# A change to a kernel

A Trainium2 kernel in raw Bass. Each change is traced through the code before it is run; then its result is given, and at the end why.

## The inputs

From the reference program:

~~~python
D_MODEL = 1024
BATCH = 1
SEQ = 256
DEPTH = 2
CTX_LEN = 256
GRID_W = 64
N_MIXERS = 2
N_MOD = 9
D_FF = 2816
S5_GROUP = 16
S5_GROUPS = D_MODEL // S5_GROUP
S5_STATE = 64
GDN_HEADS = 8
GDN_DK = D_MODEL // GDN_HEADS
GDN_DV = D_MODEL // GDN_HEADS
GDN_CONV = 5
GDN_CHUNK = 64
EPS = 1e-6
N_LAYERS_A = (DEPTH + 1) // 2
N_LAYERS_B = DEPTH // 2
kernel_name = "hybrid_s5_gdn_macaron_prefix_dit"
~~~

The reference program's inputs, by name, type and shape:

~~~text
x: float32 [1, 256, 1024]
c: float32 [1, 1024]
ctx: float32 [1, 256, 1024]
c_ctx: float32 [1024]
mod_w: float32 [2, 1024, 9216]
mod_b: float32 [2, 9216]
norm_g: float32 [2, 3, 1024]
ffn_w13: float32 [2, 2, 1024, 5632]
ffn_w2: float32 [2, 2, 2816, 1024]
s5_a_re: float32 [1, 2, 64, 64]
s5_a_im: float32 [1, 2, 64, 64]
s5_log_dt: float32 [1, 2, 64]
s5_b_re: float32 [1, 2, 64, 64, 16]
s5_b_im: float32 [1, 2, 64, 64, 16]
s5_c_re: float32 [1, 2, 64, 16, 64]
s5_c_im: float32 [1, 2, 64, 16, 64]
s5_d: float32 [1, 1024]
s5_glu_w: float32 [1, 1024, 2048]
s5_glu_b: float32 [1, 2048]
gdn_w_in: float32 [1, 1024, 4128]
gdn_conv_w: float32 [1, 5, 3072]
gdn_a_log: float32 [1, 2, 8]
gdn_dt_bias: float32 [1, 2, 8]
gdn_norm_g: float32 [1, 128]
gdn_w_out: float32 [1, 1024, 1024]
final_g: float32 [1024]
~~~

## The kernel

This version passes the check below. Parts that the changes do not touch are left out, as marked.

~~~python
from contextlib import ExitStack
import numpy as np
import concourse.bass as bass
from concourse import mybir
F32 = mybir.dt.float32
F32R = mybir.dt.float32r
ACT = mybir.ActivationFunctionType
ALU = mybir.AluOpType
P = 128
D = 1024
KT = D // P
CTX = 256
# ... lines 13 to 25 left out
C16 = 16
# ... lines 27 to 31 left out
S5_PARTS = [(0, 2), (2, KT)]
ZW = 2 * L - 1
# ... lines 34 to 39 stand in the diff
PHASES = [*ffn_phases(0), ("glu", KT, BLK), *ffn_phases(1), *ffn_phases(2), ("gdn", 2 * H, BLK), ("wo", KT // 2, BLK),
          *ffn_phases(3)]
# ... lines 42 to 55 left out
for _g in range(MG):
    MODS_DONE.append((MODS_DONE[-1] if _g else 1) + 1 + sum(vector_kind(v)[2] > 0 for v in (2 * _g, 2 * _g + 1)))
def mods_done(layer, n, kind):
    return MODS_DONE[(NMOD * layer + 3 * n + kind) // 2]
PE_GROUPS = 4
# ... lines 61 to 67 stand in the diff
X_UPDATES = [len(PARTS) * KT // 2 if k == "ffn" else KT // 2 for _, _, _, k in NORMS]
X_BEFORE = [sum(X_UPDATES[:m]) for m in range(len(NORMS) + 1)]
# ... lines 70 to 73 left out
SLOT_KIND = "".join(n[4] * b for n, b, _ in PHASES if n[:2] == "f0")
# ... lines 75 to 78 left out
def program(nc, A, out):
    ctx = ExitStack()
    with ctx:
# ... lines 82 to 85 left out
        def sb(name, shape, dt=F32, stack=None):
            return (stack or ctx).enter_context(nc.sbuf_tensor(name, shape, dt))
        x = sb("x", [P, KT, T])
        raw = sb("raw", [P, 2, BLK])
# ... lines 90 to 95 stand in the diff
        ng = sb("ng", [P, 2, 3, KT])
        fg = sb("fg", [P, KT])
# ... lines 98 to 106 left out
        gwa = sb("gwa", [P, KT, 4 * H])
        gwah = sb("gwah", [P, KT, 4 * H], F32R)
        gwal = sb("gwal", [P, KT, 4 * H], F32R)
        cvec = sb("cvec", [P, KT, 32])
        PS = ctx.enter_context(nc.psum_tensor("PS", [P, 8, 512], F32))
        def const(name):
            return consts[:, CONSTS.index(name), :]
# ... lines 114 to 165 left out
        def mm3_pair(pe, dsts, slot, cs, xh, xl, first, last):
            for part_, moving in enumerate((xh, xl, xh)):
# ... lines 168 to 171 left out
        def load_halves(sp, name, s, use, blk):
            for half in range(2):
                c = slice(HALF * half, min(HALF * half + HALF, COLS[name]))
                sp.wait_ge(wlo_ready[half][s], 1 + use)
                sp.dma_start(raw[:, s, c], blk[:, c]).then_inc(raw_in[half][s], 16)
        def load_blocks(sp, name, first=0, end=None):
            with sp.Fori(first, COUNT[name] // 2 if end is None else end) as i:
# ... lines 179 to 183 left out
        def split_hi(act, s, use):
            act.wait_ge(blk_done[s], 1 + use)
            for half in range(2):
                c = slice(HALF * half, HALF * half + HALF)
                act.wait_ge(raw_in[half][s], 16 * use + 16)
                act.activation(whi[:, s, c], raw[:, s, c], ACT.Copy).then_inc(whi_ready[half][s], 1)
        def split_lo(dve, s, use):
            for half in range(2):
                c = slice(HALF * half, HALF * half + HALF)
# ... lines 193 to 195 left out
        def blocks(eng, name, split, work, written_out=None):
            n, u0 = COUNT[name] // 2, BASE[name] // 2
            whole = n - (BASE[name] + COUNT[name] == BLOCKS)
            def one(i):
# ... lines 200 to 203 left out
            loop(eng, whole, written_out, one)
# ... lines 205 to 210 left out
        def cols(w):
            return slice(CTX * w, CTX * w + CTX)
# ... lines 213 to 238 left out
        def shift_act(act, m):
# ... lines 240 to 242 left out
            with act.Fori(0, KT) as k:
                for j, w in enumerate(halves(c0)):
# ... lines 245 to 251 left out
        def norm_pe(pe, m):
# ... lines 253 to 257 left out
            pe.matmul(dst, const("mean"), tmp[:, KT - 1, c0:T], start=False, stop=True).then_inc(ss_ready, 1)
        def squares_pool(pool, m):
# ... lines 260 to 271 left out
            with pool.Fori(0, KT // 2 - 1) as i:
                for q in range(2):
# ... lines 274 to 276 left out
                    pool.tensor_tensor(std[:, c0:T], std[:, c0:T], rstd[:, c0:T], ALU.add).then_inc(sum_step, 1)
                    pool.wait_ge(sum_step, SUM_STEPS * m + 4 * i + 2 * q + 3)
        def norm_dve(dve, m):
# ... lines 280 to 296 left out
            def low_part(k):
                for j, w in enumerate(hs):
# ... lines 299 to 301 left out
                    dve.scalar_tensor_tensor(
                        out=part(hl, k, w, turned), in0=part(tmp, k, w, False),
                        scalar=mods[:, layer, bass.ds(3 * n * KT + k, 1), w:w + 1].rearrange("p a b -> p (a b)"),
                        in1=part(hh, k, w, turned).bitcast(F32), op0=ALU.add, op1=ALU.subtract).then_inc(norm_done, 1)
# ... lines 306 to 486 left out
        def mods_rows(act, g, bank):
            act.wait_ge(mod_used[MS - 1], 1 + KT // MS * (g + 1))
            act.wait_ge(mod_turned, g)
            act.activation(rows[:, :], PS[:, bank, :], ACT.Copy).then_inc(mod_rows, 1)
# ... lines 491 to 515 left out
        def mods_take(dve, g):
# ... lines 517 to 519 left out
            dve.tensor_tensor(vector, PS[:, 6, 0:32].rearrange("p (a w) -> p a w", w=2),
                              bias.unsqueeze(2).to_broadcast([P, 16, 2]), ALU.add).then_inc(mods_ready, 1)
            dve.wait_ge(mods_ready, (MODS_DONE[g - 1] if g else 1) + 1)
            mods_derived(dve, g)
        def mods_derived(dve, g):
            vector = mods[:, :, :, :].rearrange("p l a w -> p (l a) w")[:, 16 * g:16 * g + 16, :]
            for h_ in range(2):
                layer, n, kind = vector_kind(2 * g + h_)
                one = vector[:, KT * h_:KT * h_ + KT, :]
                if kind == 1:
                    dve.scalar_tensor_tensor(out=gs[:, layer, n, :, :], in0=one, scalar=1.0,
                                             in1=ng[:, layer, n, :].unsqueeze(2).to_broadcast([P, KT, 2]),
                                             op0=ALU.add, op1=ALU.mult).then_inc(mods_ready, 1)
                elif kind == 2:
                    dve.tensor_scalar(hg[:, layer, n, :, :], one, 1.0 if n == 1 else 0.5, None, ALU.mult).then_inc(mods_ready, 1)
# ... lines 535 to 627 left out
        TABLE_AT = [6 + 3 * b for b in range(NB5)]
        def col(i):
            return v[:, i, :]
        def prep_act(act):
            act.wait_ge(s5_par, 16)
            act.activation(col(DT), s5p[:, 2, :], ACT.Exp).then_inc(v_act, 1)
            act.wait_ge(v_step, 1)
            act.activation(col(MAG), col(ER), ACT.Exp).then_inc(v_act, 1)
            act.activation(m8[:, :], col(ER), ACT.Exp, scale=float(L)).then_inc(v_act, 1)
            act.wait_ge(v_step, PREP_ANGLE)
            act.activation(col(SN), col(RR), ACT.Sin).then_inc(v_act, 1)
            act.activation(col(SH), col(RR), ACT.Sin, scale=0.5).then_inc(v_act, 1)
# ... lines 640 to 779 left out
        def zs_dve(dve, b):
            bank = after_next_slot(TABLE_AT[b] + 3)[0]
# ... lines 782 to 785 left out
            step_dve(dve, dve.scalar_tensor_tensor(out=zs[:, L - 1, :], in0=const("m16")[:, 0:C16], scalar=sd[:, b:b + 1],
                                                   in1=zs[:, L - 1, :], op0=ALU.mult, op1=ALU.add))
# ... lines 788 to 833 left out
        def tables_pe(pe, j):
            for b in range(NB5):
                for r in range(2):
                    if j == TABLE_AT[b] + 2 + 2 * r:
                        banks = after_next_slot(j)
# ... lines 839 to 855 left out
        def z_pe(pe, b, bank):
            pe.wait_ge(bx_ready, 2 * b + 2)
            pe.wait_ge(cx_ready, 2 * b + 2)
            for pr in range(GPB):
                for d in range(2):
                    for r in range(2):
# ... lines 862 to 864 left out
                        last = pe.matmul(PS[32 * pr:32 * pr + 32, bank, at:at + P], bz[:, gd, r, :], lag,
                                         start=d == 0 and r == 0, stop=True, skip_group_check=True,
                                         tile_position=(0, 32 * pr))
            last.then_inc(z_ready, 1)
        def tables_act(act, j):
            for b in range(NB5):
                for r in range(2):
                    if j == TABLE_AT[b] + 2 + 2 * r:
                        banks = after_next_slot(j)
# ... lines 874 to 899 left out
        def load_y(sp, b):
            sp.dma_start(cxS[:, b % 2, :, :, :, :].rearrange("p r g n c -> p r (g n c)"), cxd[b].rearrange("r p g n c -> p r (g n c)")).then_inc(y5_in[b % 2], 16)
            for st in range(L):
                src = bass.AP(zd.tensor, zd.offset + b * P * ZW * C16 + (L - 1 - st) * C16,
                              [[ZW * C16, C16], [C16 * ZW * C16, 8], [1, P]])
                sp.dma_start(mS[C16 * st:C16 * st + C16, b % 2, :, :], src).then_inc(y5_in[b % 2], 16)
# ... lines 906 to 908 left out
        def s5_sp(sp):
# ... lines 910 to 913 left out
            for part_, (k0, k1) in enumerate(S5_PARTS):
# ... lines 915 to 919 left out
                for st in range(L):
                    src = bass.AP(hd.tensor, hd.offset + k0 * P * T + st * NK, [[T, C16], [C16 * T, 8 * (k1 - k0)], [1, NK]])
                    sp.dma_start(U[C16 * st:C16 * st + C16, 8 * k0:8 * k1, :], src).then_inc(u_in[part_], 16)
# ... lines 923 to 939 left out
        def s5_pe(pe):
# ... lines 941 to 954 left out
            def outputs(c):
# ... lines 956 to 967 left out
                for pr in range(GPB):
                    for d in range(2):
                        for r in range(2):
                            for g2 in range(2):
                                states = slice(64 * g2, 64 * g2 + 64)
# ... lines 973 to 982 left out
        def s5_dve(dve):
# ... lines 984 to 988 left out
            for b in range(NB5):
# ... lines 990 to 998 left out
                step(dve.tensor_tensor(wre, ta[:, :, :], tb[:, :, :], ALU.add))
# ... lines 1000 to 1008 left out
                for r in range(2):
                    last = dve.tensor_tensor_scan(gr[:, r, :], mult, wr[:, r, :], 0.0, ALU.mult, ALU.add)
# ... lines 1011 to 1015 left out
            def glu(i, s):
                dt = 2 * i + s
                dve.wait_ge(sig_ready[s], i + 1)
                dve.scalar_tensor_tensor(out=gt[:, s, :], in0=PS[:, s, :], scalar=glub[:, 0, bass.ds(dt, 1)],
                                         in1=gt[:, s, :], op0=ALU.add, op1=ALU.mult).then_inc(glu_ready[s], 1)
                dve.wait_ge(glu_ready[s], 1 + i + 1)
                for w in range(2):
                    xv = x[:, bass.ds(dt, 1), cols(w)].rearrange("p a (k s) -> p (a s) k", s=L)
                    last = dve.scalar_tensor_tensor(
                        out=xv, in0=gt[:, s, :].rearrange("p (s k) -> p s k", s=L)[:, :, KC * w:KC * w + KC],
                        scalar=hg[:, 0, 1, bass.ds(dt, 1), w:w + 1].rearrange("p a b -> p (a b)"), in1=xv,
                        op0=ALU.mult, op1=ALU.add)
                last.then_inc(x_ready[s], 1)
            blocks(dve, "glu", split_lo, glu)
        def s5_pool(pool):
# ... lines 1031 to 1035 left out
            for b in range(NB5):
# ... lines 1037 to 1043 left out
                for a, c, e, f, dst, op in ((gre, ec, gim, es, hre, ALU.subtract), (gre, es, gim, ec, him, ALU.add)):
# ... lines 1045 to 1052 left out
        def s5_act(act):
# ... lines 1054 to 1056 left out
            def high_part(k):
                act.wait_ge(gelu_ready, k + 1)
                act.activation(hh[:, k, :], hS[:, k, :, :].rearrange("p s c -> p (s c)"), ACT.Copy).then_inc(zh_ready, 1)
            def decays(b):
                if b >= 2:
                    act.wait_ge(g_ready, 2 * (b - 1))
                act.activation(mlS[:, b % 2, :, 1:NK], m8[:, 8 * b:8 * b + 8].unsqueeze(2).to_broadcast([P, 8, NK - 1]), ACT.Copy)\
# ... lines 1064 to 1067 left out
            for b in range(NB5):
# ... lines 1069 to 1074 left out
                act.activation(Yt[:, b % 2, :, :].rearrange("p (r g) k -> p r g k", g=2), y, ACT.Copy).then_inc(Yt_ready, 1)
                act.wait_ge(Yt_ready, b + 1)
                for st in range(L):
                    dst = bass.AP(yd.tensor, yd.offset + b * P * T + st * NK, [[T, C16], [C16 * T, 8], [1, NK]])
                    act.dma_start(dst, Yt[C16 * st:C16 * st + C16, b % 2, :, :]).then_inc(y_out[b % 2], 16)
# ... lines 1080 to 1093 left out
            blocks(act, "glu", split_hi, gate)
        def glu_pe(pe):
            with pe.Fori(0, KT // 2) as i:
# ... lines 1097 to 1107 left out
        gst = ExitStack()
# ... lines 1109 to 1121 left out
        zo = std[:, 0:LAT]
        DTm = sb("DTm", [P, 2, NCH, CH], F32, gst)
# ... lines 1124 to 1134 stand in the diff
        vn = sb("vn", [P, 2, CH], F32, gst)
        o1 = sb("o1", [P, 2, CH], F32, gst)
# ... lines 1137 to 1139 left out
        vec = sb("vec", [P, 6, NCH, 2, H], F32, gst)
        hv = sb("hv", [P, 6, NCH, 2], F32, gst)
        gw = sb("gw", [P, 10, NCH, 2 * H], F32, gst)
        etv = sb("etv", [P, NCH, 2], F32, gst)
        oss = sb("oss", [P, 4], F32, gst)
        convw = sb("convw", [P, H, 3, 5], F32, gst)
        gpar = sb("gpar", [P, 2, 2 * H], F32, gst)
        gng = sb("gng", [P, 1], F32, gst)
        yh = sb("yh", [P, H + 1, LAT], F32R, gst)
        yl = sb("yl", [P, H + 1, LAT], F32R, gst)
        gst.close()
# ... lines 1151 to 1157 stand in the diff
        gp_in = sem("gp_in")
        gstep = sem("gstep")
# ... lines 1160 to 1164 left out
        def need(eng, name, h, n):
            eng.wait_ge(gs_[name], PER[name] * h + n + (name in ("yt", "yl", "zc", "osum")))
        def told(ins, name):
            ins.then_inc(gs_[name], 1)
        ORDER = [(0, 1, 2, 3), (1, 0, 3, 2)]
        ACT_ROUNDS = [0, 1, 2, 4, 6, 8]
        def gates_pe(pe):
# ... lines 1172 to 1181 left out
            for c in range(NCH):
                for d in range(2):
                    at_ = 128 + 16 * c + 8 * d
                    pe.matmul(PS[:, 7, at_:at_ + 8], const(f"tri{d}"), vec[:, GG, c, d, :], start=True, stop=True)
                last = pe.matmul(PS[:, 7, 192 + 16 * c:208 + 16 * c], const("one"), vec[:, GG, c, :, :].rearrange("p a b -> p (a b)"),
                                 start=True, stop=True)
            last.then_inc(gate_mm, 1)
        def gates_act(act):
            raw_ba = PS[:, 7, 0:128].rearrange("p (c j) -> p c j", j=32)
            act.wait_ge(gp_in, 16 * 4)
            act.activation(gwah[:, :, :], gwa[:, :, :], ACT.Copy).then_inc(gba_ready, 1)
# ... lines 1193 to 1204 left out
        def gates_dve(dve):
# ... lines 1206 to 1211 left out
            dtb = gpar[:, 1, :].unsqueeze(1).to_broadcast([P, NCH, 2 * H])
            ea = gpar[:, 0, :].unsqueeze(1).to_broadcast([P, NCH, 2 * H])
# ... lines 1214 to 1217 left out
            step(dve.tensor_tensor(a, raw_ba[:, :, 16:32], dtb, ALU.add))
            step(dve.scalar_tensor_tensor(out=na, in0=a, scalar=-1.0, in1=a, op0=ALU.mult, op1=ALU.min))
            dve.wait_ge(gact, 3)
            step(dve.tensor_scalar(u, e, 1.0, None, ALU.add))
            step(dve.tensor_scalar(q, u, -1.0, None, ALU.add))
# ... lines 1223 to 1226 left out
            step(dve.tensor_tensor(q, q, ln, ALU.add))
            step(dve.scalar_tensor_tensor(out=q, in0=a, scalar=0.0, in1=q, op0=ALU.max, op1=ALU.add))
# ... lines 1229 to 1237 left out
                                   vec[:, BETA, :, :, :].rearrange("p c d h -> p c (d h)"), -1.0, None, ALU.mult))
            dve.wait_ge(gact, 7)
# ... lines 1240 to 1245 stand in the diff
                for k in range(KT):
                    if k == KT // 2:
# ... lines 1248 to 1253 left out
        def gdn_pe(pe):
# ... lines 1255 to 1257 left out
            def turn_output(h):
                need(pe, "on", h, 1)
                for c in range(2):
                    last = pe.transpose(PS[:, 0, c * CH:(c + 1) * CH], on[:, c, :], const("eye"))
                told(last, "oT")
            def head(h, ends):
                pe.wait_ge(gs_["osum"], 1 + h)
                need(pe, "square", h, 1)
                told(pe.matmul(PS[:, 4, :], const("one"), sqk[:, :], start=True, stop=True), "sumsq")
                need(pe, "square", h, 2)
                told(pe.matmul(PS[:, 5, 0:LAT], const("one"), sqq[:, :], start=True, stop=True), "sumsq")
                need(pe, "hv", h, 1)
                for d in range(2):
                    for c in range(NCH):
                        last = pe.matmul(PS[:, 6 + d, c * CH:(c + 1) * CH], hv[:, GG, c, d:d + 1].to_broadcast([P, CH]),
                                         const(f"tri{d}"), start=True, stop=True)
# ... lines 1274 to 1279 left out
                for c in range(NCH):
                    last = pe.transpose(PS[:, 4, c * CH:(c + 1) * CH], kn[:, c, :], const("eye"))
# ... lines 1282 to 1290 left out
                for c in range(NCH):
                    last = pe.transpose(PS[:, 5, c * CH:(c + 1) * CH], vf[:, c * CH:(c + 1) * CH], const("eye"))
# ... lines 1293 to 1296 left out
                    last = pe.matmul(PS[:, 2, c * CH:(c + 1) * CH], kn[:, 2 + c, :], qn[:, c, :], start=True, stop=True)
                told(last, "gram")
# ... lines 1299 to 1306 stand in the diff
                need(pe, "vt", h, 1)
                need(pe, "kd", h, 2)
                for rnd in range(10):
                    for d in range(2):
                        banks = ((1, 3, 6), (4, 5, 7))[d]
                        if rnd == 0:
                            need(pe, "b0", h, 2 * d + 2)
                            need(pe, "nn", h, d + 1)
                            need(pe, "x0", h, d + 1)
                        else:
# ... lines 1317 to 1340 stand in the diff
                        c = ORDER[d][j]
                        if j:
# ... lines 1343 to 1348 left out
                            told(last, "RS")
                    for d in range(2):
                        c = ORDER[d][j]
                        if j:
                            need(pe, "r2", h, 2 * (j - 1) + d + 1)
# ... lines 1354 to 1361 stand in the diff
                        if j == 0 and d == 0:
                            need(pe, "yt", h, 1)
                        if c >= 2:
                            last = pe.matmul(PS[:, (0, 2)[d], CH:2 * CH], at[:, d, c - 2, :], vn[:, d, :], start=True, stop=True)
                        if j < NCH - 1:
                            last = pe.matmul(PS[:, (0, 2)[d], 0:CH], kd[:, d, c, :], vn[:, d, :], start=True, stop=True)
                        told(last, "KV")
            with pe.Fori(0, H - 1) as h:
                head(h, False)
            head(H - 1, True)
            pe.wait_ge(gs_["osum"], 1 + H)
            turn_output(H)
            need(pe, "yl", H, 1)
            with pe.Fori(0, COUNT["wo"] // 2) as i:
# ... lines 1376 to 1384 left out
        def gdn_act(act):
            u0 = BASE["gdn"] // 2
            def take(h):
                act.wait_ge(blk_done[0], 1 + u0 + h + 1)
                for bank, t in ((0, pk), (1, pv)):
                    told(act.activation(t[:, :, 2:CTX + 2], PS[:, bank, :].rearrange("p (a t) -> p a t", a=2), ACT.Copy), "pc")
                act.wait_ge(blk_done[1], 1 + u0 + h + 1)
                told(act.activation(pq[:, :, 2:LAT + 2], PS[:, 2:3, 0:LAT], ACT.Copy), "pc")
                act.wait_ge(gs_["zc"], 1 + h)
                told(act.activation(zn[:, :], PS[:, 3, 0:LAT], ACT.Silu), "zg")
            def shape(h):
                for j, t in enumerate((ck, cv, cq)):
# ... lines 1397 to 1414 left out
            def head(h, ends):
                output_squares(h)
                if not ends:
                    split_hi(act, 1, u0 + h + 1)
                need(act, "sumsq", h, 1)
                told(act.activation(sqk[:, :], PS[:, 4, :], ACT.Sqrt, bias=epst[:, 0:1]), "root")
                need(act, "sumsq", h, 2)
                told(act.activation(sqq[:, :], PS[:, 5, 0:LAT], ACT.Sqrt, bias=epst[:, 0:1]), "root")
                output_root(h)
                for d in range(2):
                    need(act, "dmin", h, d + 1)
                    told(act.activation(DTm[:, d, :, :], DTm[:, d, :, :], ACT.Exp), "dexp")
                if not ends:
                    split_hi(act, 0, u0 + h + 2)
                    take(h + 1)
                need(act, "vT", h, 1)
# ... lines 1431 to 1444 stand in the diff
                for j in range(2, NCH):
                    for d in range(2):
                        c = ORDER[d][j]
                        need(act, "RS", h, 2 * (j - 1) + d + 1)
                        if j == 3:
                            need(act, "oo", h, d + 1)
                        told(act.activation(o1[:, d, :], PS[:, 6 + d, 0:CH], ACT.Copy, scale=hv[:, EG, c, d:d + 1]), "o1")
            with act.Fori(0, H - 1) as h:
                head(h, False)
            head(H - 1, True)
            output_squares(H)
            output_root(H)
            blocks(act, "wo", split_hi, lambda i, s: None)
        def gdn_dve(dve):
            u0 = BASE["gdn"] // 2
            def conv_steps(h):
                for n, (src, dst, which) in enumerate(((pk, ck, 1), (pv, cv, 2), (pq, cq, 0))):
                    for tap in range(5):
                        yield n, tap, src, dst, convw[:, bass.ds(h, 1), which, tap:tap + 1].rearrange("p a b -> p (a b)")
            def conv(h, n, tap, src, dst, w):
# ... lines 1465 to 1468 left out
                else:
                    need(dve, "conv", h, 5 * n + tap)
                    told(dve.scalar_tensor_tensor(out=dst[:, :, :], in0=win, scalar=w, in1=dst[:, :, :], op0=ALU.mult, op1=ALU.add), "conv")
            split_lo(dve, 1, u0)
            split_lo(dve, 0, u0 + 1)
            for t in (pk, pv, pq):
# ... lines 1475 to 1480 stand in the diff
                conv(0, *one)
# ... lines 1482 to 1494 left out
            def head(h, ends):
                dve.tensor_copy(hv[:, :, :, :].rearrange("p a c d -> p (a c d)").unsqueeze(2),
                                vec[:, :, :, :, bass.ds(h, 1)].rearrange("p a c d h -> p (a c d) h"))
                told(dve.tensor_copy(etv[:, :, :].rearrange("p c d -> p (c d)").unsqueeze(2),
                                     gw[:, 9, :, :].rearrange("p c (d h) -> p (c d) h", h=H)[:, :, bass.ds(h, 1)]), "hv")
# ... lines 1500 to 1522 left out
                for d in range(2):
                    told(dve.tensor_tensor(kd[:, d, :, :], PS[:, 4, :].rearrange("p (c t) -> p c t", c=NCH),
                                           hv[:, EK, :, d:d + 1].to_broadcast([P, NCH, CH]), ALU.mult), "kd")
                need(dve, "gram", h, 1)
                for d in range(2):
                    need(dve, "mask", h, 3 * d + 3)
# ... lines 1529 to 1537 stand in the diff
                output_gated(h)
                ahead = [] if ends else list(conv_steps(h + 1))
                for rnd in range(10):
                    for d in range(2):
                        banks = ((1, 3, 6), (4, 5, 7))[d]
# ... lines 1543 to 1557 stand in the diff
                for j in range(NCH):
                    for d in range(2):
                        c = ORDER[d][j]
                        if j:
                            need(dve, "RS", h, 2 * (j - 1) + d + 1)
                            dve.scalar_tensor_tensor(out=r2[:, d, :], in0=PS[:, (1, 4)[d], 0:CH], scalar=hv[:, EG, c, d:d + 1],
                                                     in1=vt[:, c, :], op0=ALU.mult, op1=ALU.subtract).then_inc(gs_["r2"], 1)
                    for d in range(2):
                        c = ORDER[d][j]
                        need(dve, "TV", h, 2 * j + d + 1)
                        beta = hv[:, NBETA if j else BETA, c, d:d + 1]
                        told(dve.tensor_scalar(vn[:, d, :], PS[:, (3, 5)[d], 0:CH], beta, None, ALU.mult), "vn")
                    for d in range(2):
# ... lines 1571 to 1573 left out
                            told(dve.tensor_copy(S[:, d, :], PS[:, (0, 2)[d], 0:CH]), "S")
                        elif j < NCH - 1:
                            told(dve.scalar_tensor_tensor(out=S[:, d, :], in0=S[:, d, :], scalar=etv[:, c, d:d + 1],
                                                          in1=PS[:, (0, 2)[d], 0:CH], op0=ALU.mult, op1=ALU.add), "S")
                        if c >= 2:
                            need(dve, "o1", h, 2 * (j - 2) + d + 1)
                            told(dve.tensor_tensor(oo[:, d, c - 2, :], o1[:, d, :], PS[:, (0, 2)[d], CH:2 * CH], ALU.add), "oo")
                need(dve, "oo", h, 4)
                told(dve.tensor_tensor(oo[:, 0, :, :], oo[:, 0, :, :], oo[:, 1, :, :], ALU.add), "osum")
            with dve.Fori(0, H - 1) as h:
                head(h, False)
            head(H - 1, True)
            output_scaled(H)
            output_gated(H)
            def update(i, s):
                for ab in range(2):
                    dve.wait_ge(blk_done[s], 1 + BASE["wo"] // 2 + i + 1)
                    add_to_x(dve, 1, 1, 2 * (2 * i + s) + ab, CTX, 2 * ab + s, "turned").then_inc(x_ready[ab], 1)
            blocks(dve, "wo", split_lo, update)
        def gdn_pool(pool):
            def times_one(dst, src):
                return pool.tensor_tensor(dst[:, :].rearrange("p (a t) -> p a t", a=2), src[:, :].rearrange("p (a t) -> p a t", a=2),
                                          const("one").unsqueeze(1).to_broadcast([P, 2, CH]), ALU.mult)
            def split_output(h):
                need(pool, "yt", h, 1)
                told(pool.tensor_copy(yh[:, bass.ds(h, 1), :], yt[:, :].unsqueeze(1)), "yh")
                need(pool, "yh", h, 1)
                told(pool.tensor_tensor(yl[:, bass.ds(h, 1), :], yt[:, :].unsqueeze(1), yh[:, bass.ds(h, 1), :].bitcast(F32), ALU.subtract), "yl")
            pool.wait_ge(gate_done, 1)
            pool.wait_ge(zg_zero, 1)
            with pool.Fori(0, H) as h:
                pool.wait_ge(gs_["yt"], 1 + h)
                told(times_one(zo, zg), "zo")
                need(pool, "zo", h, 1)
                need(pool, "zg", h, 1)
                told(times_one(zg, zn), "zc")
                for d in range(2):
                    need(pool, "dexp", h, d + 1)
                    tri = const(f"tri{d}").unsqueeze(1).to_broadcast([P, 2, CH])
                    strict = const(f"strict{d}").unsqueeze(1).to_broadcast([P, NCH, CH])
                    told(pool.tensor_tensor(DTi[:, d, :, :], DTm[:, d, 2:4, :], tri, ALU.mult), "mask")
                    told(pool.tensor_tensor(DTs[:, d, :, :], DTm[:, d, :, :], strict, ALU.mult), "mask")
                    need(pool, "mask", h, 3 * d + 2)
                    told(pool.tensor_tensor(DTs[:, d, :, :], DTs[:, d, :, :], hv[:, NBETA, :, d:d + 1].to_broadcast([P, NCH, CH]), ALU.mult),
# ... lines 1618 to 1630 stand in the diff
        block = ctx.enter_context(nc.Block())
        def prime(eng, *sems):
            for group in sems:
                for one in group:
                    eng.sem_inc(one, 1)
        @block.sync
        def _(sp):
# ... lines 1638 to 1662 left out
            for name, _, _ in PHASES:
# ... lines 1664 to 1667 left out
                elif name == "gdn":
# ... lines 1669 to 1674 left out
                elif name[0] == "f" and mods_after(int(name[1]), int(name[3]))[0]:
# ... lines 1676 to 1754 left out
        def _(pool):
# ... lines 1756 to 1769 left out
                ffn_pool(pool, 3)
            if "final" in STAGES:
# ... lines 1772 to 1781 stand in the diff
    return np.moveaxis(v.reshape(*v.shape[:-1], KT, P), -1, 0)
def weight_blocks(w, cut):
    k, n = w.shape[0] // P, w.shape[1]
    t = w.reshape(k, P, n // P, P)
    return np.stack([t[:, :, c, :].transpose(1, 0, 2, 3).reshape(P, -1) for c in cut])
def layout_s5(I):
# ... lines 1788 to 1791 left out
    dt = np.broadcast_to(I["s5_log_dt"][0][:, :, None], (2, G, 64))
    b = np.stack([I["s5_b_re"][0], I["s5_b_im"][0]], axis=3)
    c = np.stack([I["s5_c_re"][0], I["s5_c_im"][0]], axis=3).transpose(0, 1, 4, 3, 2)
    return {"s5_a": np.stack([states(I["s5_a_re"][0]), states(I["s5_a_im"][0]), states(dt)], axis=1),
            "s5_b": states(b).reshape(P, NB5, 8, 2, C16).transpose(1, 0, 2, 3, 4),
            "s5_c": states(c).reshape(P, NB5, 8, 2, C16).transpose(1, 0, 2, 3, 4), "s5_d": tiles(I["s5_d"][0]),
            "glu_b": tiles(I["s5_glu_b"][0].reshape(2, D)),
            "w_glu": weight_blocks(I["s5_glu_w"][0], [[j, KT + j] for j in range(KT)])}
def layout_gdn(I):
    w = I["gdn_w_in"][0]
    conv = I["gdn_conv_w"][0].reshape(5, 3, H, P).transpose(3, 2, 1, 0)
    par = np.stack([I["gdn_a_log"][0].reshape(2 * H), I["gdn_dt_bias"][0].reshape(2 * H)])
    return {"w_gdn": weight_blocks(w[:, :4 * D], [c for h in range(H) for c in ([H + h, 2 * H + h], [h, 3 * H + h])]),
            "w_wo": weight_blocks(I["gdn_w_out"][0], [[2 * j, 2 * j + 1] for j in range(KT // 2)]),
            "g_w": w[:, 4 * D:].reshape(KT, P, 4 * H).transpose(1, 0, 2), "g_conv": conv,
            "g_par": np.broadcast_to(par, (P, 2, 2 * H)), "g_ng": I["gdn_norm_g"][0].reshape(P, 1)}
def layout(inputs):
    I = {n: np.asarray(v) for n, v in inputs.items()}
    a = {"x": np.ascontiguousarray(tiles(np.concatenate([I["ctx"][0], I["x"][0]], axis=0)).transpose(0, 2, 1)),
         "consts": constants(),
         "cvec": np.tile(np.stack([tiles(I["c_ctx"]), tiles(I["c"][0])], axis=-1), (1, 1, 16)),
# ... lines 1813 to 1817 left out
    a["mod_w"] = np.concatenate([a["mod_w"][:PE_GROUPS * KT], rows[PE_GROUPS * KT:]])
    a["cb"] = np.broadcast_to(np.stack([I["c_ctx"].reshape(D), I["c"][0].reshape(D)]), (P, 2, D))
    for f in range(4):
# ... lines 1821 to 1823 left out
        for p, (t0, t1) in enumerate(PARTS):
# ... lines 1825 to 1829 left out
    return {n: np.ascontiguousarray(v) for n, v in a.items()}
STAGES = ("s5", "gdn", "final")
def kernel(**inputs):
# ... lines 1833 to 1841 left out
    return np.ascontiguousarray(y.transpose(2, 1, 0).reshape(1, LAT, D))
~~~

## The check

Each version is built for the chip and then run in the instruction-level simulator with its race detector on. The run must end, and the outputs must be finite and agree with the reference within bounds. A version can fail by a data race, a semaphore race, a deadlock, NaN or inf, wrong values, a read of memory that it has not written, or a refusal by the build. The simulator fills memory that was never written with NaN and refuses most reads of bytes that still belong to an earlier tile.

## Change 1, to the kernel above

~~~diff
--- before.py
+++ after.py
@@ -34,6 +34,7 @@
 H = 8
 CH = 128
 NCH = T // CH
+SUB = CH // 2
 def ffn_phases(f):
     return [one for p, (t0, t1) in enumerate(PARTS)
             for one in ((f"f{f}p{p}a", t1 - t0, BLK), (f"f{f}p{p}b", KT // 2, 2 * (t1 - t0) * P))]
@@ -61,7 +62,7 @@
 def mods_where(f, p):
     g = MODS_IN.get((f, p))
     return g is not None and g >= PE_GROUPS
-CONSTS = ["mean", "one", "eye", "tri0", "tri1", "strict0", "strict1", "bd16", "e32", "e64", "e128", "m16"]
+CONSTS = ["mean", "one", "eye", "tri0", "tri1", "strict0", "strict1", "blocks", "joins", "m16"]
 NORMS = [(0, 0, 0, "ffn"), (0, 1, 0, "s5"), (0, 2, 0, "ffn"), (1, 0, 0, "ffn"), (1, 1, 0, "gdn"), (1, 2, CTX, "ffn")]
 NORM_OF_FFN = [0, 2, 3, 5]
 X_STAGE_OF_FFN = [0, 2, 3, 5]
@@ -90,6 +91,7 @@
         whi = sb("whi", [P, 2, BLK], F32R)
         wlo = sb("wlo", [P, 2, BLK], F32R)
         consts = sb("consts", [P, len(CONSTS), P])
+        sb("consts_end", [P, 2, P])
         mods = sb("mods", [P, 2, NMOD * KT, 2])
         gs = sb("gs", [P, 2, 3, KT, 2])
         hg = sb("hg", [P, 2, 3, KT, 2])
@@ -1124,11 +1126,13 @@
         DTs = sb("DTs", [P, 2, NCH, CH], F32, gst)
         DTi = sb("DTi", [P, 2, 2, CH], F32, gst)
         NT = sb("NT", [P, 2, NCH, CH], F32, gst)
-        NN = sb("NN", [P, 2, NCH, CH], F32, gst)
-        X = sb("X", [P, 2, NCH, CH], F32, gst)
-        BT = sb("BT", [P, 2, NCH, CH], F32, gst)
-        BB = sb("BB", [P, 2, NCH, CH], F32, gst)
-        EE = sb("EE", [P, 2, 3, NCH, CH], F32, gst)
+        NN = sb("NN", [P, 2, NCH, SUB], F32, gst)
+        NNo = sb("NNo", [P, NCH, SUB], F32, gst)
+        X = sb("X", [P, 2, NCH, SUB], F32, gst)
+        XX = sb("XX", [P, 2, NCH, CH], F32, gst)
+        BT = sb("BT", [P, 2, NCH, SUB], F32, gst)
+        BB = sb("BB", [P, 2, NCH, SUB], F32, gst)
+        sb("gst_free", [P, 2 * NCH * CH + 2 * NCH * CH - NCH * SUB], F32, gst)
         at = sb("at", [P, 2, 2, CH], F32, gst)
         S = sb("S", [P, 2, CH], F32, gst)
         r2 = sb("r2", [P, 2, CH], F32, gst)
@@ -1151,7 +1155,7 @@
         BETA, NBETA, GG, GC, EG, EK = range(6)
         PER = {"hv": 1, "pc": 3, "zg": 1, "conv": 15, "silu": 3, "square": 2, "sumsq": 2, "root": 2, "recip": 2, "kn": 2,
                "kT": 1, "vT": 1, "vt": 1, "kd": 2, "gram": 2, "zc": 1, "zo": 1, "gcB": 2, "dmin": 2, "dexp": 2, "mask": 6, "nt": 2, "at": 2,
-               "ntT": 2, "nn": 2, "b0": 4, "x0": 2, "ee": 2, "prod": 20, "eva": 12, "evd": 20, "RS": 6, "r2": 6, "TV": 8,
+               "ntT": 3, "nn": 3, "b0": 4, "x0": 2, "xx": 2, "prod": 20, "eva": 12, "evd": 20, "RS": 6, "r2": 6, "TV": 8,
                "vn": 8, "KV": 8, "S": 6, "o1": 4, "oo": 4, "osum": 1, "oss": 2, "oroot": 1, "orec": 1, "on": 1, "oT": 1,
                "yt": 1, "yh": 1, "yl": 1}
         gs_ = {n: sem("g_" + n) for n in PER}
@@ -1240,6 +1244,13 @@
             dve.sem_inc(gate_done, 1)
         def half_columns(t, d, level):
             return t.rearrange("p (b two j) -> p b two j", two=2, j=16 << level)[:, :, 1 - d, :]
+        def sub(i):
+            return slice(SUB * i, SUB * i + SUB)
+        bd16, eye_sub = const("blocks")[:, 0:SUB], const("blocks")[:, SUB:2 * SUB]
+        def join(level, d):
+            return const("joins")[:, SUB // 2 * (2 * level + d):SUB // 2 * (2 * level + d + 1)]
+        def small(pe, dst, lhsT, rhs, at_row, at_col):
+            return pe.matmul(dst, lhsT, rhs, start=True, stop=True, tile_position=(SUB * at_row, SUB * at_col))
         def project_pe(pe, h, meets_norm=False):
             for s, c0 in ((0, 0), (1, CTX)):
                 weights_in(pe, 0, s, BASE["gdn"] // 2 + h)
@@ -1299,8 +1310,14 @@
                 for d in range(2):
                     need(pe, "nt", h, d + 1)
                     for c in range(NCH):
-                        last = pe.transpose(PS[:, 6 + d, c * CH:(c + 1) * CH], NT[:, d, c, :], const("eye"))
+                        for i in range(2):
+                            last = small(pe, PS[sub(i), 6 + d, c * SUB:(c + 1) * SUB], NT[sub(i), d, c, sub(i)], eye_sub[sub(i), :], i, i)
                     told(last, "ntT")
+                for c in range(NCH):
+                    for d in range(2):
+                        last = small(pe, PS[sub(1 - d), 0, (NCH + c) * SUB:(NCH + c + 1) * SUB], NT[sub(d), d, c, sub(1 - d)],
+                                     eye_sub[sub(d), :], d, 1 - d)
+                told(last, "ntT")
                 turn_output(h)
                 if not ends:
                     need(pe, "zg", h + 1, 1)
@@ -1317,24 +1334,36 @@
                             need(pe, "evd", h, 2 * (rnd - 1) + d + 1)
                             if rnd - 1 in ACT_ROUNDS:
                                 need(pe, "eva", h, 2 * ACT_ROUNDS.index(rnd - 1) + d + 1)
-                            if rnd == 4:
-                                need(pe, "ee", h, d + 1)
+                            if rnd == 8:
+                                need(pe, "nn", h, 3)
                         todo = [[(BB, BT), (BT, BB)], [(BB, X), (BB, BT), (BT, BB)], [(BB, X), (BT, BB)], [(BB, X)]]
                         level = (rnd - 4) // 2
                         if rnd < 4:
                             for (lt, rt), bank in zip(todo[rnd], banks):
                                 for c in range(NCH):
-                                    last = pe.matmul(PS[:, bank, c * CH:(c + 1) * CH], lt[:, d, c, :], rt[:, d, c, :], start=True, stop=True)
-                        elif rnd % 2 == 0:
+                                    for i in range(2):
+                                        last = small(pe, PS[sub(i), bank, c * SUB:(c + 1) * SUB], lt[sub(i), d, c, :], rt[sub(i), d, c, :], i, i)
+                        elif rnd in (4, 6):
                             for c in range(NCH):
-                                pe.transpose(PS[:, banks[0], c * CH:(c + 1) * CH], X[:, d, c, :], const("eye"))
+                                for i in range(2):
+                                    small(pe, PS[sub(i), banks[0], c * SUB:(c + 1) * SUB], X[sub(i), d, c, :], eye_sub[sub(i), :], i, i)
                             for c in range(NCH):
-                                last = pe.matmul(PS[:, banks[1], c * 64:(c + 1) * 64], EE[:, d, level, c, :],
-                                                 half_columns(X[:, d, c, :], d, level), start=True, stop=True)
+                                for i in range(2):
+                                    last = small(pe, PS[sub(i), banks[1], c * SUB // 2:(c + 1) * SUB // 2], NN[sub(i), d, c, :],
+                                                 half_columns(X[sub(i), d, c, :], d, level), i, i)
+                        elif rnd in (5, 7):
+                            for c in range(NCH):
+                                for i in range(2):
+                                    last = small(pe, PS[sub(i), banks[2], c * SUB // 2:(c + 1) * SUB // 2], BT[sub(i), d, c, :],
+                                                 BB[sub(i), d, c, 0:SUB // 2], i, i)
+                        elif rnd == 8:
+                            for c in range(NCH):
+                                small(pe, PS[sub(d), banks[0], c * SUB:(c + 1) * SUB], X[sub(d), d, c, :], eye_sub[sub(d), :], d, d)
+                                last = small(pe, PS[sub(d), banks[1], c * SUB:(c + 1) * SUB], NNo[sub(1 - d), c, :],
+                                             X[sub(1 - d), d, c, :], 1 - d, d)
                         else:
                             for c in range(NCH):
-                                last = pe.matmul(PS[:, banks[2], c * 64:(c + 1) * 64], BT[:, d, c, :],
-                                                 BB[:, d, 0:2, :].rearrange("p a t -> p (a t)")[:, c * 64:(c + 1) * 64], start=True, stop=True)
+                                last = small(pe, PS[sub(d), banks[2], c * SUB:(c + 1) * SUB], BT[sub(d), d, c, :], BB[sub(d), d, c, :], d, d)
                         told(last, "prod")
                 for j in range(NCH):
                     for d in range(2):
@@ -1354,8 +1383,9 @@
                             rhs = r2[:, d, :]
                         else:
                             need(pe, "evd", h, 19 + d)
+                            need(pe, "xx", h, d + 1)
                             rhs = vt[:, c, :]
-                        told(pe.matmul(PS[:, (3, 5)[d], 0:CH], X[:, d, c, :], rhs, start=True, stop=True), "TV")
+                        told(pe.matmul(PS[:, (3, 5)[d], 0:CH], XX[:, d, c, :], rhs, start=True, stop=True), "TV")
                     for d in range(2):
                         c = ORDER[d][j]
                         need(pe, "vn", h, 2 * j + d + 1)
@@ -1431,14 +1461,17 @@
                 told(act.activation(vt[:, :, :].rearrange("p c t -> p (c t)"), PS[:, 5, :], ACT.Copy), "vt")
                 for d in range(2):
                     need(act, "ntT", h, d + 1)
-                    told(act.activation(NN[:, d, :, :].rearrange("p c t -> p (c t)"), PS[:, 6 + d, :], ACT.Copy), "nn")
+                    told(act.activation(NN[:, d, :, :].rearrange("p c t -> p (c t)"), PS[:, 6 + d, 0:NCH * SUB], ACT.Copy), "nn")
+                need(act, "ntT", h, 3)
+                told(act.activation(NNo[:, :, :].rearrange("p c t -> p (c t)"), PS[:, 0, NCH * SUB:2 * NCH * SUB], ACT.Copy), "nn")
                 for n, rnd in enumerate(ACT_ROUNDS):
                     for d in range(2):
                         banks = ((1, 3, 6), (4, 5, 7))[d]
                         need(act, "prod", h, 2 * rnd + d + 1)
                         copies = {0: [(BT, 0)], 1: [(BT, 1), (BB, 2)], 2: [(BB, 1)]}.get(rnd, [(BT, 0)])
+                        rows_ = sub(d) if rnd == 8 else slice(0, P)
                         for t, b in copies:
-                            last = act.activation(t[:, d, :, :].rearrange("p c t -> p (c t)"), PS[:, banks[b], :], ACT.Copy)
+                            last = act.activation(t[rows_, d, :, :].rearrange("p c t -> p (c t)"), PS[rows_, banks[b], 0:NCH * SUB], ACT.Copy)
                         told(last, "eva")
                 if not ends:
                     shape(h + 1)
@@ -1475,6 +1508,8 @@
                 dve.memset(t[:, :, 0:2], 0.0)
                 dve.memset(t[:, :, CTX + 2:CTX + 4], 0.0)
             dve.memset(zg[:, :], 0.0).then_inc(zg_zero, 1)
+            for d in range(2):
+                dve.memset(XX[sub(1 - d), d, :, sub(d)], 0.0)
             dve.memset(oo[:, :, :, :], 0.0).then_inc(gs_["osum"], 1)
             gates_dve(dve)
             for one in conv_steps(0):
@@ -1529,9 +1564,12 @@
                     told(dve.tensor_tensor(NT[:, d, :, :], PS[:, 0, :].rearrange("p (c t) -> p c t", c=NCH), DTs[:, d, :, :], ALU.mult), "nt")
                 for d in range(2):
                     need(dve, "nt", h, d + 1)
-                    told(dve.tensor_tensor(BT[:, d, :, :], NT[:, d, :, :], const("bd16").unsqueeze(1).to_broadcast([P, NCH, CH]), ALU.mult), "b0")
+                    for i in range(2):
+                        last = dve.tensor_tensor(BT[sub(i), d, :, :], NT[sub(i), d, :, sub(i)],
+                                                 bd16[sub(i), :].unsqueeze(1).to_broadcast([SUB, NCH, SUB]), ALU.mult)
+                    told(last, "b0")
                     need(dve, "nn", h, d + 1)
-                    told(dve.tensor_tensor(BB[:, d, :, :], NN[:, d, :, :], const("bd16").unsqueeze(1).to_broadcast([P, NCH, CH]), ALU.mult), "b0")
+                    told(dve.tensor_tensor(BB[:, d, :, :], NN[:, d, :, :], bd16.unsqueeze(1).to_broadcast([P, NCH, SUB]), ALU.mult), "b0")
                 need(dve, "gram", h, 2)
                 for d in range(2):
                     told(dve.tensor_tensor(at[:, d, :, :], PS[:, 2, 0:2 * CH].rearrange("p (c t) -> p c t", c=2), DTi[:, d, :, :], ALU.mult), "at")
@@ -1543,15 +1581,22 @@
                         level = (rnd - 4) // 2
                         need(dve, "prod", h, 2 * rnd + d + 1)
                         if rnd == 0:
-                            last = dve.tensor_copy(BB[:, d, :, :].rearrange("p c t -> p (c t)"), PS[:, banks[1], :])
+                            last = dve.tensor_copy(BB[:, d, :, :].rearrange("p c t -> p (c t)"), PS[:, banks[1], 0:NCH * SUB])
                         elif rnd < 4:
                             xd = X[:, d, :, :].rearrange("p c t -> p (c t)")
-                            last = dve.tensor_tensor(xd, xd, PS[:, banks[0], :], ALU.add)
-                        elif rnd % 2 == 0:
-                            last = dve.tensor_copy(BB[:, d, 0:2, :].rearrange("p c t -> p (c t)"), PS[:, banks[1], 0:256])
+                            last = dve.tensor_tensor(xd, xd, PS[:, banks[0], 0:NCH * SUB], ALU.add)
+                        elif rnd in (4, 6):
+                            last = dve.tensor_tensor(BB[:, d, :, 0:SUB // 2],
+                                                     PS[:, banks[1], 0:NCH * SUB // 2].rearrange("p (c t) -> p c t", c=NCH),
+                                                     join(level, d).unsqueeze(1).to_broadcast([P, NCH, SUB // 2]), ALU.mult)
+                        elif rnd in (5, 7):
+                            xd = half_columns(X[:, d, :, :].rearrange("p c t -> p (c t)"), d, level)
+                            last = dve.tensor_tensor(xd, xd, PS[:, banks[2], 0:NCH * SUB // 2].rearrange("p (b j) -> p b j", j=C16 << level), ALU.add)
+                        elif rnd == 8:
+                            last = dve.tensor_copy(BB[sub(d), d, :, :].rearrange("p c t -> p (c t)"), PS[sub(d), banks[1], 0:NCH * SUB])
                         else:
-                            xd = half_columns(X[:, d, :, :].rearrange("p c t -> p (c t)"), d, level)
-                            last = dve.tensor_tensor(xd, xd, PS[:, banks[2], 0:256].rearrange("p (b j) -> p b j", j=16 << level), ALU.add)
+                            last = dve.tensor_copy(XX[sub(d), d, :, sub(1 - d)],
+                                                   PS[sub(d), banks[2], 0:NCH * SUB].rearrange("p (c t) -> p c t", c=NCH))
                         told(last, "evd")
                         if ahead:
                             conv(h + 1, *ahead.pop(0))
@@ -1618,13 +1663,13 @@
                          "mask")
                 for d in range(2):
                     need(pool, "b0", h, 2 * d + 1)
-                    told(pool.tensor_tensor(X[:, d, :, :], BT[:, d, :, :], const("eye").unsqueeze(1).to_broadcast([P, NCH, CH]), ALU.add), "x0")
+                    told(pool.tensor_tensor(X[:, d, :, :], BT[:, d, :, :], eye_sub.unsqueeze(1).to_broadcast([P, NCH, SUB]), ALU.add), "x0")
+                split_output(h)
                 for d in range(2):
-                    need(pool, "nn", h, d + 1)
-                    for n, name in enumerate(("e32", "e64", "e128")):
-                        last = pool.tensor_tensor(EE[:, d, n, :, :], NN[:, d, :, :], const(name).unsqueeze(1).to_broadcast([P, NCH, CH]), ALU.mult)
-                    told(last, "ee")
-                split_output(h)
+                    need(pool, "evd", h, 15 + d)
+                    for i in range(2):
+                        last = pool.tensor_copy(XX[sub(i), d, :, sub(i)], X[sub(i), d, :, :])
+                    told(last, "xx")
             pool.wait_ge(gs_["yt"], 1 + H)
             told(times_one(zo, zg), "zo")
             split_output(H)
@@ -1772,10 +1817,18 @@
                 squares_pool(pool, 6)
 def constants():
     r, c = np.arange(P)[:, None], np.arange(P)[None, :]
-    same = {b: r // b == c // b for b in (16, 32, 64, 128)}
+    q = r % SUB
+    inner = np.concatenate([q // C16 == np.arange(SUB) // C16, q == np.arange(SUB)], axis=1)
+    joins = []
+    for level in range(2):
+        j = C16 << level
+        b, k = np.arange(SUB // 2) // j, np.arange(SUB // 2) % j
+        for d in range(2):
+            col = 2 * j * b + j * (1 - d) + k
+            joins.append((q // (2 * j) == col // (2 * j)) & (q // j % 2 == d))
     made = {"mean": np.full((P, P), 1.0 / D), "one": np.ones((P, P)), "eye": r == c,
-            "tri0": r <= c, "tri1": r >= c, "strict0": r < c, "strict1": r > c, "bd16": same[16],
-            "m16": r % C16 == c, "e32": same[32] & ~same[16], "e64": same[64] & ~same[32], "e128": same[128] & ~same[64]}
+            "tri0": r <= c, "tri1": r >= c, "strict0": r < c, "strict1": r > c, "blocks": inner,
+            "joins": np.concatenate(joins, axis=1), "m16": r % C16 == c}
     return np.stack([np.asarray(made[n], np.float32) for n in CONSTS], axis=1)
 def tiles(v):
     v = np.asarray(v)
~~~

### Trace

1. The hunks in order.
- `SUB = 64`.
- `CONSTS` drops `bd16, e32, e64, e128` and gains `blocks, joins`: 12 entries become 10. The pad `consts_end` is [P,2,P].
- `NN, X, BT, BB` narrow to [P,2,4,64]. `NNo` [P,4,64], `XX` [P,2,4,128] and the pad `gst_free` are new; `EE` goes.
- `PER`: `ntT` 3, `nn` 3, `xx` 2, `ee` removed.
- Helpers `sub`, `bd16`, `eye_sub`, `join`, `small` (a 64×64 matmul with `tile_position`).
- PE: tiled transposes into banks 6+d, and off-diagonal blocks into bank 0, columns 256:512.
- PE rounds 0 to 9 are tiled, with a new `need nn 3` at round 8. TV reads `XX` after `xx`.
- ACT: narrower `NN` copies, an `NNo` copy from bank 0, round 8 on rows `sub(d)`.
- DVE: memsets of `XX`, split `b0`, new evacuations.
- Pool: `X` from `eye_sub`, `split_output(h)` moved up, `XX` diagonal copies.
- `constants()`.

2. Space, in floats per partition. The old five tensors take 4·1024 + 3072 = 7168. The new set is 512 + 256 + 512 + 1024 + 512 + 512 + `gst_free` 1792 = 5120, which is 8 KiB less. The constants stay at 12·128 with the pad, so they move no later address.

3. Operand shapes. `NT[sub(i), d, c, sub(i)]` and `eye_sub[sub(i), :]` are 64×64 and start at partition 64i, the row position. For the off-diagonal block the operands start at 64d and the output at 64(1−d), passed as `d, 1 - d`. Round 8 passes `1 - d, d` for operands at `sub(1 - d)` and output at `sub(d)`. Positions match the start partitions, as the Trainium skill, "TensorE: Matmul & The Clock Gate", requires. The DVE pair `NT[sub(i)…]`, `bd16[sub(i), :]` starts on one partition. `blocks` is 64+64 columns and `joins` is 4·32 = 128.

4. Do two row tiles write the same bank and quadrant unsynchronised? The Trainium skill, "PSUM — Partial Sum Buffer", says that different row tiles may not access one bank together without software synchronisation. Its measured collision is per bank × quadrant.
- Diagonal tiles (0,0) and (64,64) share a bank but write partitions 0-63 and 64-127.
- Bank 0 receives row tile 0 on partitions 64-127 and row tile 64 on 0-63, again disjoint.
- In round 8, d=0, bank 1 gets tile (0,0) and bank 3 gets tile (64,0), in different banks.
- Bank 3 rows 0-63 had row tile 0 in round 6. Round 8 first waits `evd` 15, which follows round 6's `prod`.

No two row tiles meet on one quadrant. A detector that judges by whole bank would still flag the pairs, and that remains a risk.

5. Counts per head. PE tells `ntT` twice in the d loop and once after it, 3 in all. ACT tells `nn` 3 times in the order NN0, NN1, NNo, so the existing `need nn d+1` still names NN. Pool tells `xx` twice. For h=0, TV waits `xx` ≥ 1, 2; for h=3, ≥ 7, 8; for h=7, ≥ 15, 16. `evd` 15+d equals 2·7+d+1, which is round 7, the last write of `X[:, d]`.

6. Bank 0, the new write in columns 256:512. Who reads it earlier? DVE's `nt` operations read `PS[:, 0, :]`, and PE has passed `need(pe, "nt", h, 2)` before these matmuls, so both reads are complete.

7. Bank 0 after that write. PE runs `told(last, "ntT")` and then at once `turn_output(h)`. That function waits only on `need(pe, "on", h, 1)` and transposes into `PS[:, 0, c*CH:(c+1)*CH]`, columns 0:256, on all 128 partitions. ACT waits `need(act, "ntT", h, 3)` and reads `PS[:, 0, 256:512]` on all partitions.
- Is ACT's read ordered against PE's transposes? The read follows `ntT` 3, which fires before the transposes.
- The transposes wait on `on`, which comes from the output path after `output_root(h)`. ACT issues that earlier in `head`, before the `NNo` copy, so `on` carries no knowledge of `nn` 3.
- PE first waits `nn` 3 at round 8.

A TensorE write and a ScalarE read therefore touch bank 0, on the same quadrants, with no edge between them. The page cited in step 4 counts this as a collision even at disjoint columns. It occurs already at h=0.

8. A second pair on bank 0. After `oT`, a consumer reads columns 0:256 to form `yt`. The body of `output_gated` is left out. DVE calls it after `need nn d+1`, which reaches only 2, so a read of bank 0 there would also be unordered against ACT's `NNo` read.

9. A third pair. After `turn_output`, `if not ends: need(pe, "zg", h + 1, 1)` leads to lines left out. The next printed write of bank 0 is KV, `PS[:, 0, 0:CH]` and `CH:2*CH`, which comes after round 8's `need nn 3` and is ordered after the `NNo` copy. In the other direction, `take(h + 1)` reads bank 0 before `zg` is told, but PE's new write precedes `need zg h+1`. What orders `take`'s read ahead of the gram write to bank 0 lies in omitted lines, and the new write follows that gram write.

10. `XX`. The memset covers `XX[sub(1-d), d, :, sub(d)]`, DVE round 9 writes `[sub(d), d, :, sub(1-d)]`, and Pool writes both diagonals, so all four quarters are written before TV. Pool's write in head h+1 follows `evd` of head h+1, which DVE tells after its waits on TV 1 to 8 of head h. The memset precedes `gates_dve` and many waited DVE steps, and PE waits `evd` 19+d before reading.

11. Deadlock? Pool needs `yt` h in `split_output(h)` before `xx`. DVE's `output_gated(h)` comes before the rounds, and PE's `turn_output` does too. `evd` 15+d needs only `x0`, which Pool has already told. No cycle appears.

12. Unwritten reads. In round 8, ACT reads rows `sub(d)` of banks[0] and DVE reads rows `sub(d)` of banks[1], both just written. Round 9 uses the same rows of `BT` and `BB`. The `NNo` source is covered by d=0 and d=1. In rounds 4 and 6, columns 0:128 of banks[1] are written on both halves.

13. Values. For d=0, `NT` is strictly upper triangular and `NN` holds the transposes of its diagonal 64×64 blocks. Round 4 forms NT·X[:, odd columns], and `join` keeps rows of the even half in the same 32-block. Round 5 multiplies by X through `BT` = Xᵀ, giving X11·N12·X22. Round 8 uses `NNo[sub(1)]` = N12ᵀ, so N12·X22 lands on rows 0-63, and round 9 stores X11 times that in the upper right. The case d=1 mirrors this, so the arithmetic agrees.

14. Weighing. Counts, coverage and algebra hold. Step 7 shows an unordered PE write and ACT read on bank 0 in every head. Step 8 probably adds a second pair, and step 4 a weaker possibility of the same kind. The bytes are disjoint, so the version passes only if the detector judges by address alone. The forecast is a PSUM bank conflict reported as a data race in the first head.

Verdict before the run: it fails with a data race (chance of passing: 27 in 100).

### Result

The version failed with a data race.

~~~text
PsumBankConflict: PSUM bank conflict (core 0): Activation READ(PS) and the earlier PE WRITE(PS) both use PSUM bank 0, partitions 0-31, and nothing orders them: the earlier instruction is PE instruction #6472 and engine Activation is only synchronized with PE instructions through #6470.
Prior Instruction I-7896 :  PE Matmult out=[dt.float32@PS_set+128:[[4096, 128], [1, 128]]] in=[dt.float32@consts_set+256:[[1280, 128], [1, 128]], dt.float32@on_set+128:[[256, 128], [1, 128]]] start_tensor_calc=True stop_tensor_calc=True is_transpose=True tile_size=(128, 128) tile_position=(0, 0)  update:S[g_oT]++1
Current Instruction I-2576 : ACT Activation wait:S[g_ntT]>=R[Activation_tmp_2573] out=[dt.float32@NNo_set:[[256, 128], [1, 256]]] in=[dt.float32@PS_set+256:[[4096, 128], [1, 256]], 0, 1, 0] func=ActivationFunctionType.Copy  update:S[g_nn]++1
~~~

## Trying a fix

Step 7 found it. PE #6472 is the `on` transpose to `PS_set+128` that increments `g_oT`; ACT's copy into `NNo_set` from `PS_set+256` waits on `g_ntT` and knows PE only through #6470. PE must know `nn` 3 before `turn_output(h)`, which also orders step 8's pair.

~~~diff
--- before.py
+++ after.py
@@ -1319,4 +1319,5 @@
                                      eye_sub[sub(d), :], d, 1 - d)
                 told(last, "ntT")
+                need(pe, "nn", h, 3)
                 turn_output(h)
                 if not ends:
~~~

The transposes now follow ACT's `NNo` copy, and a reader that waits for `oT` inherits that order. No count or space changes. ACT needs only `ntT` 3 for that copy, told before the new wait; its earlier `take(h + 1)` was already needed for `zg`, with no PE work in between, so no cycle appears. The later wait at round 8 stays harmless. Remaining risk: the tiled rounds and `XX` have not yet been run past this fault. Chance of passing: 82 in 100.

The patched version failed with a data race.

~~~text
RaceCondition: Serialization hazard (Pool instruction with Q7 core 4 reading SBUF partitions 64-79 then Pool instruction with Q7 core 0 reading SBUF partitions 64-79): the earlier instruction is Pool instruction #384 and engine Pool is only synchronized with Pool instructions through #383 when the current instruction issues; two Q7 cores both reading, or both writing, the same 16 SBUF partitions at the same time can corrupt data and hang the Pool engine (seen on trn2 hardware). Make the Pool engine wait for the earlier instruction's completion before it issues the current one.
Earlier instruction:
I-14500 :  PL TensorTensor out=[dt.float32r@yl_set:R[Pool_tmp_14501][[2304, 128], [1, 256]]] in=[dt.float32@yt_set:[[256, 128], [1, 256]], dt.float32@yh_set:R[Pool_tmp_14497][[2304, 128], [1, 256]]] op=AluOpType.subtract  update:S[g_yl]++1
Current instruction:
[cut]
~~~

### A second try, on top of the first

The bank 0 fault is gone; another one that it hid now shows. Pool #384 is `split_output(h)`'s `yl` subtraction: it starts at partition 0, so core 4 reads 64-79. The current instruction is cut, but is likely the `XX` copy with `i` = 1: its operands start at partition 64, so core 0 reads 64-79. `evd` 15+d proves `x0`, not `yl`; Pool knows only #383. Change 1 set it off with these half copies behind the moved `split_output(h)`. The same slip stands at the loop's end: the next full-height `times_one(zo, zg)` waits on `yt` 1+h, which `split_output` has already seen, so core 4 can meet core 0's last copy. The repair here waits for `yl` before the copies and `xx` 2 after them. Between copies no wait is needed: each half keeps the same core.

~~~diff
--- before.py
+++ after.py
@@ -1667,4 +1667,5 @@
                     told(pool.tensor_tensor(X[:, d, :, :], BT[:, d, :, :], eye_sub.unsqueeze(1).to_broadcast([P, NCH, SUB]), ALU.add), "x0")
                 split_output(h)
+                need(pool, "yl", h, 1)
                 for d in range(2):
                     need(pool, "evd", h, 15 + d)
@@ -1672,4 +1673,5 @@
                         last = pool.tensor_copy(XX[sub(i), d, :, sub(i)], X[sub(i), d, :, :])
                     told(last, "xx")
+                need(pool, "xx", h, 2)
             pool.wait_ge(gs_["yt"], 1 + H)
             told(times_one(zo, zg), "zo")
~~~

`need` adds 1 for `yl`, so head h waits for h+2, which is the primed 1 plus h+1 subtractions; `xx` waits for 2h+2, exactly what Pool has told. Both waits are for Pool's own issued work, so neither can deadlock. They separate full-height from half-height instructions on both sides, also before the final `times_one`. What remains is a third fault in code not yet reached, such as the later rounds or the values. Chance of passing: 84 in 100.

The patched version passed the check.

The patched version passed the simulator's check; it was not run on a chip. The first patch removed the bank 0 report, and both together pass. The first try's "with no PE work in between" is wrong: `turn_output(h)` stands between the new wait and the one on `zg`. No cycle follows, since `take(h + 1)` waits only on `blk_done` and `zc`, and by the printed lines `zc` waits for the `yt` of the head before, Pool's own `zo` and the `zg` of the earlier `take(h)`. No run tested the loop-end wait on `xx` alone. The patch cures both faults with real waits. It gives up overlap: `turn_output(h)` now waits for the `NNo` copy, and the `XX` copies for `yl`. By the printed lines, `split_output(h)` placed behind the copies with one `xx` wait between would also serve (not run; the body of `output_gated` is left out).

## Why change 1 failed

The first fault breaks a rule in the message and in the Trainium skill, "PSUM — Partial Sum Buffer": two engines on one bank × quadrant need ordering even at disjoint columns. By that page an overlap on a chip raises `PSUM_COLLISION` and corrupts the read (not run). In the passing kernel the same transposes were safe because ACT read banks 6+d after `ntT`, and PE had waited `nt` 2 for DVE's reads of bank 0.

The second fault's rule is in the second message: two Q7 cores may not both read, or both write, the same 16 partitions at the same time, so Pool must wait for its own earlier instruction. The cores are counted from the operand's start partition. Before the change the printed Pool operations of this loop started at partition 0 and gave each core the same partitions every time. Only the new copies with `i` = 1 start at 64. That one of them is the cut current instruction is read from the code.

The trace in hindsight. Step 7 decided the first failure and named the reported pair. No step looked at the Q7 cores, which decided the second. Step 11 is false in "`evd` 15+d needs only `x0`": it waits on `prod` 15+d, behind `b0`, `nn`, `eva` and, through `nt`, Pool's `mask`; no cycle follows even so.

Step 9 is false in saying that `need(pe, "zg", h + 1, 1)` leads to lines left out: the next line is the printed `need(pe, "vt", h, 1)`. Step 7's origin of `on`, step 8's second pair and step 9's ordering of `take` rested on left-out lines. The first message names no head, so "already at h=0" comes from the code alone. Step 4's doubt is settled for the checker only: the patched version keeps two row tiles per bank on disjoint quadrants. The patches also leave step 13's arithmetic as it was.

To carry over. When a change parks a result in the free columns of a PSUM bank already in use, list every access to that bank × quadrant by an engine other than the reader's, the producer's own included, between the producer's increment and the reader's completion. Each one must be ordered against that read, by waits already there or by a new one, whatever columns it touches. The new write must likewise be ordered after the other engines' earlier accesses to that bank × quadrant.
